# A change to a kernel

A Trainium2 kernel in raw Bass for eight cores. Each change is traced through the code before it is run; then its result is given, and at the end why.

## The inputs

From the reference program:

~~~python
D_MODEL = 2048
BATCH = 4
SEQ = 2048
DEPTH = 2
D_MIX = D_MODEL
D_BRANCH = D_MIX // 4
RWKV_HEAD = 64
RWKV_HEADS = D_BRANCH // RWKV_HEAD
RWKV_LORA_W = 64
RWKV_LORA_A = 64
RWKV_GN_EPS = 64e-5
ATT_HEAD = 64
ATT_Q_HEADS = D_BRANCH // ATT_HEAD
ATT_KV_HEADS = 2
ATT_GROUP = ATT_Q_HEADS // ATT_KV_HEADS
WINDOW = 128
ATT_BLOCK = WINDOW
NEG_INF = -1e30
POOL_WINDOWS = (2, 4, 8, 16)
POOL_GROUPS = len(POOL_WINDOWS)
POOL_CH = D_BRANCH // POOL_GROUPS
SGU_CHUNK = 128
SGU_GROUPS = 4
SGU_CH = D_BRANCH // SGU_GROUPS
LN_EPS = 1e-5
NORM_EPS = 1e-6
A_COLS = 3 * D_BRANCH + RWKV_LORA_W + RWKV_LORA_A
B_COLS = D_BRANCH + 2 * ATT_KV_HEADS * ATT_HEAD
C_COLS = D_BRANCH
D_COLS = 2 * D_BRANCH
G_COLS = D_MIX
D_IN = A_COLS + B_COLS + C_COLS + D_COLS + G_COLS
SPLITS = (A_COLS, A_COLS + B_COLS, A_COLS + B_COLS + C_COLS, A_COLS + B_COLS + C_COLS + D_COLS)
def setup_inputs(seed: int = 0) -> dict:
    key = jax.random.key(seed)
    ks = jax.random.split(key, 24)
    L = DEPTH
    nrm = lambda k, shape, s: jax.random.normal(k, shape, jnp.float32) * s
    return {
        'x': nrm(ks[0], (BATCH, SEQ, D_MODEL), 1.0),
        'pre_norm_w': 1.0 + nrm(ks[1], (L, D_MODEL), 0.02),
        'post_norm_w': 1.0 + nrm(ks[2], (L, D_MODEL), 0.02),
        'w_in': nrm(ks[3], (L, D_MODEL, D_IN), D_MODEL ** -0.5),
        'shift_mu': jax.random.uniform(ks[4], (L, A_COLS), jnp.float32),
        'rwkv_w0': jax.random.uniform(ks[5], (L, D_BRANCH), jnp.float32, -4.0, 1.0),
        'rwkv_w_up': nrm(ks[6], (L, RWKV_LORA_W, D_BRANCH), 0.1),
        'rwkv_a0': nrm(ks[7], (L, D_BRANCH), 0.1),
        'rwkv_a_up': nrm(ks[8], (L, RWKV_LORA_A, D_BRANCH), 0.1),
        'rwkv_k_k': 0.85 + nrm(ks[9], (L, D_BRANCH), 0.02),
        'rwkv_k_a': 1.0 + nrm(ks[10], (L, D_BRANCH), 0.02),
        'rwkv_r_k': nrm(ks[11], (L, RWKV_HEADS, RWKV_HEAD), 0.1),
        'rwkv_ln_w': 1.0 + nrm(ks[12], (L, D_BRANCH), 0.02),
        'rwkv_ln_b': nrm(ks[13], (L, D_BRANCH), 0.02),
        'attn_sinks': nrm(ks[14], (L, ATT_Q_HEADS), 0.5),
        'pool_w': nrm(ks[15], (L, POOL_GROUPS, POOL_CH, POOL_CH), POOL_CH ** -0.5),
        'pool_scale': 1.0 + nrm(ks[16], (L, D_BRANCH), 0.02),
        'sgu_norm_w': 1.0 + nrm(ks[17], (L, D_BRANCH), 0.02),
        'sgu_w': nrm(ks[18], (L, SGU_GROUPS, SGU_CHUNK, SGU_CHUNK), 0.5 * SGU_CHUNK ** -0.5),
        'sgu_b': 1.0 + nrm(ks[19], (L, SGU_GROUPS, SGU_CHUNK), 0.02),
        'w_out': nrm(ks[20], (L, D_MIX, D_MODEL), D_MIX ** -0.5),
    }
~~~

## The kernel

This version passes the check below. Parts that the changes do not touch are left out, as marked.

~~~python
import contextlib
import numpy as np
import ml_dtypes
import concourse.bass as bass
import concourse.mybir as mybir
from concourse.bass_utils import run_bass_kernel_spmd
F32 = mybir.dt.float32
BF16 = mybir.dt.bfloat16
AF = mybir.ActivationFunctionType
ALU = mybir.AluOpType
AX = mybir.AxisListType
D = 2048
SEQ = 2048
TB = 512
C0 = -0.6065306597126334
GN_EPS = 64e-5
LN_EPS = 1e-5
NORM_EPS = 1e-6
L = 2
NEG = -1e30
UNITS = [("F", 0, 0), ("F", 1, 0), ("F", 2, 0), ("S", 0, 1), ("F", 3, 0), ("S", 1, 1), ("R", 2, 1), ("R", 3, 1)]
NU = len(UNITS)
ROWS = {0: (0, 1024), 1: (1024, 2048)}
def lay(u):
    return UNITS[u][2]
def full(u):
    return UNITS[u][0] != "S"
def unit(kinds, block, layer):
    return [u for u in range(NU) if UNITS[u][0] in kinds and UNITS[u][1:] == (block, layer)][0]
def beside_light(u):
    return u >= 0 and u + 1 < NU and not full(u + 1)
def first(u):
    return u == 0
def before(u, par=False, layer=False):
    for v in range(u - 1, -1, -1):
        if (lay(v) == lay(u)) if layer else (full(v) and (not par or (u - v) % 2 == 0)):
            return v
    return -1
NT = 72
NW = 3
GCOLS = {}
# ... lines 42 to 58 left out
for _g, _cols in group_cols().items():
    GCOLS[_g] = (_c, len(_cols))
    _c += len(_cols)
NCOL = _c
for _i in range(8):
    GCOLS["O%d" % _i] = (256 * _i, 256)
GNAMES = list(GCOLS)
FULL_ONLY = ("gn1", "gn2", "yt", "ldo", "o1", "o2", "o3", "S", "T", "V", "OT", "kp", "bd", "pm", "dn", "sg", "zp")
CHAIN = ("hb", "z0", "sv", "post")
def ok(u):
    return 0 <= u < NU
def window(w):
    s = [[] for _ in range(NT)]
    small = [[] for _ in range(NT)]
    def put(t, u, *stage):
        if ok(u) and (full(u) or stage[0] not in FULL_ONLY):
            (s if stage[0] in CHAIN else small)[t].append((stage[0], u) + stage[1:])
# ... lines 76 to 98 left out
        for i, at in enumerate((5, 6, 7)):
            put(t + at, u, "pb", p, i)
        put(t + 8 + 2 * (w < 0 and p == 0), u, "pc", p)
    put(49 if w >= 0 else 48, w + 1, "lo")
    back, light = ok(w - 1) and full(w - 1), ok(w) and not full(w)
    gat = ok(w - 1) and UNITS[w - 1][0] == "R"
    if light:
        post = ((33, 40, 41, 42), (33, 42, 43, 44), (44, 44, 45, 46), (46, 46, 47, 48))
    else:
        post = ((20, 26, 27, 28), (20, 28, 29, 30), (29 + 2 * gat, 30, 31, 32 + gat), (31 + 2 * gat, 32, 33, 34 + gat))
    for i, (a, b, c, d) in enumerate(post):
        put(a, w - 1, "ldo", i)
        put(b, w - 1, "o1", i)
        put(c, w - 1, "o2", i)
        put(d, w - 1, "o3", i)
    gat = ok(w + 1) and UNITS[w + 1][0] == "R"
    if w < 0:
        pre = ((33, 34, 35, 37), (33, 36, 37, 39), (33, 38, 39, 41), (33, 40, 41, 43))
# ... lines 117 to 144 left out
WORK = {"z0": 512, "sv": 1280, "post": 1536, "ltrb": 1024, "akrk": 1024, "lt": 512, "tk": 768, "yt": 256, "lora": 1024, "pc": 520, "S": 1024,
        "T": 1024, "V": 1024, "OT": 512, "n3": 2048, "bd": 1024, "pm": 512, "sg": 512}
CHUNK = 8192
def dense(w):
    back, light = ok(w - 1) and full(w - 1), ok(w) and not full(w)
    gat = ok(w + 1) and UNITS[w + 1][0] == "R"
    r = lambda t: t if back else 0
    d = [(w, "A2a", 2, 0, 5), (w, "A2b", 1, 0, 9), (w - 1, "GA1", 2, 3, 5), (w, "A3a", 2, 10, 14), (w, "A3b", 1, 10, 18)]
    d += [(w - 1, "O%d" % i, 2, 6, 39 if light else 25) for i in range(8)]
    d += [(w, "X1", 2, 0, 25)] * first(w)
    d += [(w, "Q0", 2, r(26), 29), (w, "Q1", 2, r(26), 30), (w, "C0", 2, r(31), 34), (w, "C1", 2, r(31), 35), (w, "V0", 2, r(35), 40), (w, "V1", 2, r(35), 42),
          (w, "U0", 2, r(35), 47), (w, "U1", 2, r(35), 49)]
    d += [(w + 1, "X0", 2, 33 if light else 47 + gat, 48), (w + 1, "A0a", 2, 50, 52), (w + 1, "A0b", 1, 50, 55), (w + 1, "A1a", 2, 57 if w < 0 else 56, 60), (w + 1, "A1b", 1, 57 if w < 0 else 56, 63)]
    d += [(w, "GA0", 2, 39, 71), (w, "GC0", 2, 45, 71), (w, "GC1", 2, 45, 71), (w + 1, "X1", 2, 33 if light else 48, 71)][:4 if w >= 0 else 3]
    d += [(w, g, 2, 57, 71) for g in ("GD0", "GD1")] + [(w, g, 2, 66, 71) for g in ("GB0", "GB1")]
    return [x for x in d if ok(x[0])]
def parts(u, g, c):
    if full(u):
        return [CHUNK // 4] * 4
    if (g, c) == ("X0", 0) or g[0] == "A" and (g[2], c) != ("a", 0):
        return [CHUNK // 4] * 4
    last = UNITS[u][1] == 1
    if g[0] == "A":
        return [16] if last else []
    if g[0] == "X":
        return [1024, 1024] if last else []
    if g[0] == "C" and c == 1:
        return [2048, 2048] if last else []
    return []
def deal(w, s, small):
    todo = []
    for u, g, cnt, lo, hi in dense(w):
        for c in range(cnt):
            n = parts(u, g, c)
            todo += [(lo, hi, n[i], u, g, c, i, len(n)) for i in range(len(n))]
    used = [sum(WORK.get(st[0], 0) for st in s[t] + small[t]) for t in range(NT)]
    total = sum(x[2] for x in todo)
    level = 0
    while sum(max(0, level - x) for x in used) < total:
        level += 64
    given = aim = 0
    last = None
    for t in range(NT):
        aim += max(0, level - used[t])
        due = 0
        for hi in sorted({x[1] for x in todo}):
            due = max(due, sum(x[2] for x in todo if x[1] <= hi) / (max(hi, t) - t + 1))
        amount = max(due, aim - given)
        mine, got = [], 0
        while todo:
            x = min((x for x in todo if x[0] <= t), key=lambda x: (x[3:5] != last, x[1]), default=None)
            if x is None or got + x[2] / 2 > amount and min(y[1] for y in todo) > t:
                break
            todo.remove(x)
            last = x[3:5]
            got += x[2]
            mine.append(x)
        given += got
        line = []
        for x in mine:
            line.append([("mm",) + x[3:]])
            if x[6] == x[7] - 1:
                line[-1].append(("ch",) + x[3:6])
        rest = small[t]
        n, m = len(line), len(rest)
        for i in range(max(n, m)):
            for y in line[i * n // max(n, m):(i + 1) * n // max(n, m)]:
                s[t] += y
            s[t] += rest[i * m // max(n, m):(i + 1) * m // max(n, m)]
    assert not todo, (w, todo)
    return s
STAGES = [st for w in range(-1, NU + 1) for sl in window(w) for st in sl]
JL = list(dict.fromkeys((st[1], st[2]) for st in STAGES if st[0] == "mm"))
J = {ug: j for j, ug in enumerate(JL)}
FIRST_ONLY = ("X0", "A0a", "A0b", "A1a", "A1b")
FIRST = {}
for _j, (_u, _g) in enumerate(JL):
    FIRST.setdefault((lay(_u), _g), _j)
KEPT = dict(FIRST)
for _g in FIRST_ONLY:
    KEPT[0, _g] = J[1, _g]
FIRSTC, LASTC, LASTIN = {}, {}, {}
for st in STAGES:
    if st[0] == "ch":
        FIRSTC.setdefault((st[1], st[2]), st[3])
        LASTC[st[1], st[2]] = st[3]
        if st[2][0] != "O":
            LASTIN[st[1]] = st[1:]
BANK, LASTUSE = {}, {}
def deal_banks():
    users, out = [], {}
    for n, st in enumerate(STAGES):
        if st[0] == "mm":
            if st[4] == 0:
                users.append((n, ("ch",) + st[1:4]))
        elif st[0] == "ch":
            out[st] = n
        else:
            mine = []
            if st[0] in ("S", "T", "V", "OT", "bd", "pm", "sg"):
                mine = [st]
            elif st[0] == "lora":
                mine = [("LW",) + st[1:], ("LA",) + st[1:]]
            elif st[0] == "pc":
                mine = [("SS",) + st[1:]] + ([("BO",) + st[1:]] if full(st[1]) else [])
            elif st[0] == "n3":
                mine = [("NT",) + st[1:] + (h,) for h in range(2)]
            for x in mine:
                users.append((n, x))
                out[x] = n
    held = [None] * 3
    for n, x in users:
        b = min(range(3), key=lambda b: -1 if held[b] is None else out[held[b]])
        assert held[b] is None or out[held[b]] <= n, (x, held)
        BANK[x], LASTUSE[x] = b, held[b]
        held[b] = x
deal_banks()
GATES = [st[1:] for st in STAGES if st[0] == "ch" and st[2][0] == "G"]
GN = {x: n for n, x in enumerate(GATES)}
CB = {}
# ... lines 265 to 269 left out
NCB = _o
MU, W0, A0, KK, KA, RK, PSC, SNW, LNW, LNB = 0, 13, 17, 21, 25, 29, 33, 37, 41, 45
NPC = 49
OMU, OKA, NKK, MUF, HKK = 0, 13, 17, 21, 34
NDC = 38
# ... lines 275 to 278 left out
    def put(name, v):
        cb[:, slice(*CB[name])] = v
# ... lines 281 to 313 left out
class Sig:
    def __init__(self, nc, stack, name, by=1):
        self.name = name
        self.by = by
        self.sem = stack.enter_context(nc.semaphore("s_" + name))
        self.n = 0
        self.at = {}
    def hit(self, *step):
        self.n += self.by
        self.at[step] = self.n
        return self.sem, self.by
    def mark(self, *step):
        self.at[step] = self.n
class Queue:
    def __init__(self, e):
        self.e = e
        self.past = {}
    def wait_ge(self, sig, *step):
        n = sig.at.get(step, 0)
        if n > self.past.get(sig.name, 0):
            self.e.wait_ge(sig.sem, n)
            self.past[sig.name] = n
class Dry:
    def __getattr__(self, name):
        return lambda *a, **k: self
def prevG(u, g):
    return (u, g - 1) if g else (u - 1, 7)
def nextG(u, g):
    return (u, g + 1) if g < 7 else (u + 1, 0)
def prevP(u, p):
    return (u, p - 1) if p else (u - 1, 3)
def build():
    nc = bass.Bass("TRN2", target_bir_lowering=False)
    stack = contextlib.ExitStack()
    def din(name, shape, dt=F32):
        return nc.dram_tensor(name, list(shape), dt, kind="ExternalInput").ap()
# ... lines 350 to 368 left out
    out_d = nc.dram_tensor("out", [1024, D], F32, kind="ExternalOutput").ap()
    wsc = nc.dram_tensor("wsc", [L, len(GNAMES), 128, 16 * 256], BF16).ap()
    xs_d = [nc.dram_tensor("xs%d" % i, [1024, D], F32).ap() for i in range(2)]
    def sb(name, shape, dt=F32, stk=stack):
        return stk.enter_context(nc.sbuf_tensor("s_" + name, list(shape), dt))
    hT = [sb("hT%d" % i, [128, 16, TB], BF16) for i in range(2)]
    yT = sb("yT", [128, 16, TB], BF16)
    wbuf = [sb("wbuf%d" % i, [128, 16 * 256], BF16) for i in range(NW)]
# ... lines 377 to 402 left out
    AR = [sb("AR%d" % p, [128, 4, 2, 128], BF16) for p in range(4)]
    BT = [sb("BT%d" % p, [128, TB], BF16) for p in range(4)]
    KT = [sb("KT%d" % p, [128, TB], BF16) for p in range(4)]
    vSb = [sb("vSb%d" % p, [128, TB], BF16) for p in range(4)]
    bv = [sb("bv%d" % p, [128, TB], BF16) for p in range(4)]
# ... lines 408 to 413 left out
    LR = [sb("LR%d" % i, [128, 2, 2, 256], BF16) for i in range(2)]
    AKR = [sb("AKR%d" % i, [128, 2, 2, 256], BF16) for i in range(2)]
    L0 = sb("L0", [128, 4, 128], BF16)
    TK = [sb("TK%d" % i, [128, 3, 256], BF16) for i in range(2)]
# ... lines 418 to 439 left out
    sq = sb("sq", [128, TB], BF16)
# ... lines 441 to 446 left out
    PT = [sb("PT%d" % i, [128, 4, 2, 128], BF16) for i in range(2)]
# ... lines 448 to 456 left out
    PS = [stack.enter_context(nc.psum_tensor("ps%d" % i, [128, 512], F32)) for i in range(8)]
    S0, S1, S2, PA, PB = PS[0:5]
    PR = PS[5:8]
    def xin(u, i):
        return o[:, i, :] if u == 0 and i >= 2 else xt[i % 2][:, :]
    def xres(u, i):
        return yT[:, 8 * (i % 2):8 * (i % 2) + 8, :].rearrange("p k t -> p (k t)").bitcast(F32) if beside_light(u) else xt[i % 2][:, :]
    def C_(name, a=0, b=None):
        lo, hi = CB[name]
        return cb[:, lo + a:(hi if b is None else lo + b)]
    def pc(u, off, n=1):
        l = lay(u)
        return pcol[:, l * NPC + off: l * NPC + off + n]
    def dc(u, off, n=1):
        l = lay(u)
        return dcol[:, l * NDC + off: l * NDC + off + n]
    SIGS = []
    def sig(name, by=1):
        s = Sig(nc, stack, name, by)
        SIGS.append(s)
        return s
    p_ch, a_ch, v_ch = sig("pe_chunk"), sig("act_chunk"), sig("dve_chunk")
    p_ln, a_ln, v_ln, g_ln = sig("pe_lane"), sig("act_lane"), sig("dve_lane"), sig("pool_lane")
    p_pr, a_pr, v_pr = sig("pe_prep"), sig("act_prep"), sig("dve_prep")
    p_at, a_at, v_at, g_at = sig("pe_att"), sig("act_att"), sig("dve_att"), sig("pool_att")
    p_nm, a_nm, v_nm, g_nm = sig("pe_norm"), sig("act_norm"), sig("dve_norm"), sig("pool_norm")
# ... lines 483 to 486 left out
    d_w = [sig("dma_w%d" % i, 16) for i in range(NW)]
    d_cast = [sig("dma_cast%d" % i, 16) for i in range(NW)]
    d_scr = [sig("dma_scratch%d" % i, 16) for i in range(NW)]
    d_x = [sig("dma_x%d" % i, 16) for i in range(2)]
    d_xs = [sig("dma_first_x%d" % i, 16) for i in range(2)]
    d_gx = [sig("dma_gather%d" % i, 16) for i in range(2)]
    d_o = [sig("dma_out%d" % i, 16) for i in range(2)]
    d_pw, d_br, d_fb = sig("dma_normw", 16), sig("dma_sgub", 16), sig("dma_bfirst", 16)
    def bank(*user):
        return PR[BANK[user]]
    def wait_bank(q, *user):
        if LASTUSE[user] is None:
            return
        k, a = LASTUSE[user][0], LASTUSE[user][1:]
        if k == "ch":
            if a[1][0] == "A" or a[1:] == ("X0", 0):
                q.wait_ge(v_ch, *a)
            else:
                q.wait_ge(a_ch, *a)
        elif k == "LW":
            q.wait_ge(a_pr, *a, "sgw")
        elif k == "LA":
            q.wait_ge(a_pr, *a, "av")
        elif k == "SS":
            q.wait_ge(v_pr, *a, "bmax")
        elif k == "BO":
            q.wait_ge(v_pr, *a, "bv")
        elif k == "S":
            q.wait_ge(a_at, *a, "x")
# ... lines 516 to 521 left out
        elif k == "NT":
            q.wait_ge(a_nm, *a, "hT")
        elif k == "bd":
            q.wait_ge(a_pl, *a, "pd")
# ... lines 526 to 529 left out
    def wait_yT(q, u):
        v = before(u)
        q.wait_ge(p_ch, v, "O7", 1)
        if beside_light(v):
            for i in (2, 3):
                q.wait_ge(d_o[i % 2], v, i)
    def pe_chunk(q, u, g, c, part, of):
        e = q.e
        j = J[u, g]
        W = GCOLS[g][1]
        wt = wbuf[j % NW][:, 0:16 * W].rearrange("p (k n) -> p k n", k=16)
        if part == 0:
            q.wait_ge(d_cast[j % NW], j)
            q.wait_ge(d_w[j % NW], j)
            if g[0] == "O":
                q.wait_ge(v_ch, u, "GA1", 1)
            else:
                q.wait_ge(a_nm, u, 3, 1, "hT")
            wait_bank(q, "ch", u, g, c)
        P = bank("ch", u, g, c)
        h = hT[u % 2]
# ... lines 551 to 557 left out
        elif not full(u) and (g, c) == ("X1", 1):
            for k in ks:
                mm = e.matmul(P[:, 0:128], lhsT=h[:, k, 384:512], rhs=wt[:, k, 128:256], start=(k == 0), stop=(k == 15))
        elif not full(u) and g[0] == "X" and (g, c) != ("X0", 0):
            for k in ks:
                mm = e.matmul(P[:, 0:128], lhsT=wt[:, k, c * 128:(c + 1) * 128], rhs=h[:, k, 384:512], start=(k == 0), stop=(k == 15))
        elif g[0] in "OCV":
            src = yT if g[0] == "O" else h
            ii, k0 = part // 2, 8 * (part % 2)
            i = 2 * c + ii
            for k in range(k0, k0 + 8):
                mm = e.matmul(P[:, ii * 256:(ii + 1) * 256], lhsT=src[:, k, i * 128:(i + 1) * 128], rhs=wt[:, k, :], start=(k == 0), stop=(k == 15))
        elif (g, c) == ("X1", 1):
            i = part
# ... lines 572 to 576 left out
        if part == of - 1:
            mm.then_inc(*p_ch.hit(u, g, c))
    def pe_prep(q, kind, u, p):
        e, l = q.e, lay(u)
        if kind == "lora":
            q.wait_ge(a_pr, u, "lora")
            q.wait_ge(v_pr, u, "lora")
            q.wait_ge(v_set, "wl")
            cs = slice(p * 128, (p + 1) * 128)
            wait_bank(q, "LW", u, p)
            e.matmul(bank("LW", u, p)[:, :], lhsT=wl[0:64, l, cs], rhs=lora_t[0:64, :], start=True, stop=True).then_inc(*p_pr.hit(u, p, "w"))
            wait_bank(q, "LA", u, p)
            e.matmul(bank("LA", u, p)[:, :], lhsT=wl[64:128, l, cs], rhs=lora_t[64:128, :], start=True, stop=True).then_inc(*p_pr.hit(u, p, "a"))
        elif kind == "pc":
            q.wait_ge(a_pr, u, p, "sq")
            wait_bank(q, "SS", u, p)
            for ch in range(4):
                mm = e.matmul(bank("SS", u, p)[:, ch * 2:ch * 2 + 2], lhsT=sq[:, ch * 128:(ch + 1) * 128], rhs=C_("hsel"), start=True, stop=True)
            mm.then_inc(*p_pr.hit(u, p, "ss"))
            if not full(u):
                p_pr.mark(u, p, "bo")
                return
            q.wait_ge(v_pr, u, p, "rkp")
            wait_bank(q, "BO", u, p)
            e.matmul(bank("BO", u, p)[:, :], lhsT=C_("bones"), rhs=rkp[:, :], start=True, stop=True).then_inc(*p_pr.hit(u, p, "bo"))
    def pe_lane(q, kind, u, g, k=0):
        e = q.e
# ... lines 604 to 608 left out
        G, M = (u, g), prevG(u, g)
# ... lines 610 to 681 left out
        elif kind == "post":
            q.wait_ge(v_ln, G, "Z", 6)
            q.wait_ge(v_ln, G, "TB")
            U = Zt[1]
# ... lines 686 to 695 left out
            N = nextG(u, g)
# ... lines 697 to 711 left out
    def pe_att(q, kind, u, i, g=0, e_=0):
# ... lines 713 to 715 left out
        if kind == "S":
# ... lines 717 to 725 left out
            P = bank("S", u, i, g, e_)
# ... lines 727 to 740 left out
        elif kind == "T":
            q.wait_ge(a_at, u, i, g, 1, "x")
            wait_bank(q, "T", u, i, g)
            P = bank("T", u, i, g)[:, :].bitcast(BF16)
# ... lines 745 to 750 left out
        elif kind == "V":
# ... lines 752 to 754 left out
            P = bank("V", u, i)
# ... lines 756 to 766 left out
        elif kind == "OT":
            q.wait_ge(v_at, u, i, "ot")
            wait_bank(q, "OT", u, i)
            P = bank("OT", u, i)[:, :].bitcast(BF16)
# ... lines 771 to 773 left out
    def pe_norm(q, u, i):
        q.wait_ge(v_nm, u, i, "xn")
        xb = xin(u, i).bitcast(BF16)
        for h in range(2):
            wait_bank(q, "NT", u, i, h)
            P = bank("NT", u, i, h)[:, :].bitcast(BF16)
            for k in range(8):
                c0 = (h * 8 + k) * 128
                mm = q.e.transpose(P[:, k * 128:(k + 1) * 128], xb[:, c0:c0 + 128], C_("ident"))
            mm.then_inc(*p_nm.hit(u, i, h))
    def pe_pool(q, kind, u, g):
        e, l = q.e, lay(u)
        if kind == "bd":
            q.wait_ge(a_ch, u, "C1", 1)
            wait_bank(q, "bd", u, g)
            P = bank("bd", u, g)
# ... lines 790 to 814 left out
    def pe_sgu(q, u, g):
        e, l = q.e, lay(u)
        q.wait_ge(v_sg, u, 3, "vn")
        q.wait_ge(v_set, "wsT1")
        wait_bank(q, "sg", u, g)
        for i in range(4):
            mm = e.matmul(bank("sg", u, g)[:, i * 128:(i + 1) * 128], lhsT=vtok[:, i, g * 128:(g + 1) * 128], rhs=wsT[:, l, g, :], start=True, stop=True)
        mm.then_inc(*p_sg.hit(u, g))
# ... lines 823 to 825 left out
        for st in STAGES:
# ... lines 827 to 841 left out
    def shift_of(g, c):
        if g == "X0":
            return 12, tr
        p = int(g[1])
        return (8 + p, tv) if g[2] == "b" else ((p, tr), (4 + p, tk_))[c]
    def act_chunk(q, u, g, c):
        e, par = q.e, u % 2
        P = bank("ch", u, g, c)
# ... lines 850 to 909 left out
    def act_prep(q, kind, u, p=0, half=0):
# ... lines 911 to 940 left out
        elif kind == "pb" and half == 0:
            q.wait_ge(v_ch, u, "A%da" % p, 1)
            q.wait_ge(p_pr, pp[0], pp[1], "ss")
            e.activation(out=sq[:, :], in_=tk_[:, :], func=AF.Square, scale=pc(u, KK + p)).then_inc(*a_pr.hit(u, p, "sq"))
    def act_lane(q, kind, u, g, k=0):
        e = q.e
        b = g % 2
        G, M = (u, g), prevG(u, g)
# ... lines 949 to 963 left out
    def act_att(q, kind, u, i, g=0, e_=0):
        e = q.e
        alone = first(u) and i == 0
        if kind == "S":
            P = bank("S", u, i, g, e_)
# ... lines 969 to 995 left out
    def act_norm(q, kind, u, i):
        e = q.e
        if kind in ("n1", "o1"):
            if kind == "n1":
                q.wait_ge(d_xs[i % 2] if u == 0 and i >= 2 else d_x[i % 2], u, i, "n")
                q.wait_ge(d_gx[i % 2], u, i, "n")
                if u > 1:
                    q.wait_ge(p_ch, *LASTIN[u - 2])
                src = xin(u, i)
                n = i
            else:
                q.wait_ge(a_ch, u, "O7", 1)
                src = o[:, i, :]
                n = 4 + i
            q.wait_ge(v_nm, u - 1 if kind == "n1" else before(u), i, kind)
            if kind == "o1" and beside_light(u):
                q.wait_ge(a_nm, u, i - 1, "o1")
                q.wait_ge(p_at, u, 3, 1, 1, "S")
                junk = qTb[:, :, :].rearrange("p c (k t) -> p (c k) t", k=4)
            else:
                junk = hT[u % 2][:, :, i * 128:(i + 1) * 128]
            e.activation(out=junk, in_=src.rearrange("p (k t) -> p k t", k=16), func=AF.Square, scale=float(D) ** -0.5,
                         accum_out=nsm[:, n, 0:1]).then_inc(*a_nm.hit(u, i, kind))
        elif kind == "n3":
            for h in range(2):
                q.wait_ge(p_nm, u, i, h)
                q.wait_ge(a_nm, u, i, "n1")
                e.copy(out=hT[u % 2][:, h * 8:(h + 1) * 8, i * 128:(i + 1) * 128],
                       in_=bank("NT", u, i, h)[:, :].bitcast(BF16).rearrange("p (k t) -> p k t", k=8)).then_inc(*a_nm.hit(u, i, h, "hT"))
    def act_prog(q):
        q.wait_ge(d_cst, "all")
        for st in STAGES:
# ... lines 1028 to 1044 left out
    def dve_set(q):
        e = q.e
        q.wait_ge(d_cst, "all")
        for l in range(L):
            o0, d0 = l * NPC, l * NDC
            e.tensor_scalar(out=dcol[:, d0 + OMU:d0 + OMU + 13], in0=pcol[:, o0 + MU:o0 + MU + 13], scalar1=-1.0, scalar2=1.0, op0=ALU.mult, op1=ALU.add)
            e.tensor_scalar(out=dcol[:, d0 + OKA:d0 + OKA + 4], in0=pcol[:, o0 + KA:o0 + KA + 4], scalar1=-0.5, scalar2=1.0, op0=ALU.mult, op1=ALU.add)
            e.tensor_scalar(out=dcol[:, d0 + HKK:d0 + HKK + 4], in0=pcol[:, o0 + KK:o0 + KK + 4], scalar1=0.5, scalar2=None, op0=ALU.mult).then_inc(*v_set.hit("ka%d" % l))
            q.wait_ge(v_set, "ka%d" % l)
            for c0, c1 in ((W0, W0 + 8), (KA, KA + 4)):
                e.tensor_scalar(out=pcol[:, o0 + c0:o0 + c1], in0=pcol[:, o0 + c0:o0 + c1], scalar1=0.5, scalar2=None, op0=ALU.mult)
            e.tensor_scalar(out=dcol[:, d0 + NKK:d0 + NKK + 4], in0=pcol[:, o0 + KK:o0 + KK + 4], scalar1=-1.0, scalar2=None, op0=ALU.mult)
        e.tensor_scalar(out=dcol[:, NDC + MUF:NDC + MUF + 13], in0=pcol[:, NPC + MU:NPC + MU + 13], scalar1=flag[:, 0:1], scalar2=None, op0=ALU.mult)
        e.tensor_scalar(out=nsk[:, :], in0=sk[:, :], scalar1=-1.0, scalar2=None, op0=ALU.mult).then_inc(*v_set.hit("cols"))
        q.wait_ge(v_set, "cols")
    def dve_stage(q):
        e = q.e
        q.wait_ge(d_stg, "all")
        e.tensor_copy(out=poolw[:].rearrange("p l g n -> p l (g n)"), in_=stg[1][:]).then_inc(*v_set.hit("poolw"))
        for l in range(L):
            e.tensor_tensor(out=wsT[:, l, :, :].rearrange("p g i -> p (g i)"), in0=stg[2][:, l, :], in1=triu[:, :], op=ALU.mult).then_inc(*v_set.hit("wsT%d" % l))
    def dve_chunk(q, u, g, c):
        e, l = q.e, lay(u)
        P = bank("ch", u, g, c)
        if not full(u) and g[0] == "A" and g[2] == "a" and c == 0:
            ci = int(g[1])
            q.wait_ge(p_ch, u, g, c)
            e.tensor_copy(out=carry[:, l, ci:ci + 1], in_=P[:, 0:1]).then_inc(*v_ch.hit(u, g, c))
        elif g[0] == "A" or (g, c) == ("X0", 0):
# ... lines 1074 to 1104 left out
    def dve_prep(q, kind, u, p=0, half=0):
# ... lines 1106 to 1166 left out
    def dve_lane(q, kind, u, g, k=0):
# ... lines 1168 to 1171 left out
        G, M = (u, g), prevG(u, g)
# ... lines 1173 to 1228 left out
        elif kind == "gn1":
            M = M if full(M[0]) else (before(u), 7)
# ... lines 1231 to 1242 left out
        elif kind == "gn2":
            M = M if full(M[0]) else (before(u), 7)
# ... lines 1245 to 1250 left out
        elif kind == "yt":
            q.wait_ge(p_ln, G, "yt")
            q.wait_ge(v_pr, u, pr[1], "bv")
            for pi in range(2):
                p = pr[pi]
# ... lines 1256 to 1258 left out
    def dve_att(q, kind, u, i, g=0, e_=0):
# ... lines 1260 to 1285 left out
    def dve_norm(q, kind, u, i):
        e = q.e
        if kind in ("n1", "o1"):
            n = i if kind == "n1" else 4 + i
            q.wait_ge(a_nm, u, i, kind)
            q.wait_ge(g_nm, u - 1 if kind == "n1" else before(u), i, kind)
            e.tensor_scalar(out=nsm[:, n, 2:3], in0=nsm[:, n, 0:1], scalar1=NORM_EPS, scalar2=None, op0=ALU.add)\
                .then_inc(*v_nm.hit(u, i, kind))
        elif kind == "n2":
            q.wait_ge(g_nm, u, i, "n1")
            q.wait_ge(d_pw, u, "pre")
            q.wait_ge(a_nm, u, i, "n1")
            e.scalar_tensor_tensor(out=xin(u, i).bitcast(BF16)[:, 0:D], in0=xin(u, i), scalar=nsm[:, i, 3:4], in1=pw[:, :], op0=ALU.mult, op1=ALU.mult)\
                .then_inc(*v_nm.hit(u, i, "xn"))
        elif kind == "o2":
            q.wait_ge(g_nm, u, i, "o1")
            q.wait_ge(d_pw, u, "post")
            e.scalar_tensor_tensor(out=o[:, i, :], in0=o[:, i, :], scalar=nsm[:, 4 + i, 3:4], in1=pw[:, :], op0=ALU.mult, op1=ALU.mult)\
                .then_inc(*v_nm.hit(u, i, "o2"))
        elif kind == "o3":
            q.wait_ge(v_nm, u, i, "o2")
            q.wait_ge(d_x[i % 2], u, i, "o")
            q.wait_ge(d_gx[i % 2], u, i, "o")
            e.tensor_tensor(out=xres(u, i), in0=xres(u, i), in1=o[:, i, :], op=ALU.add).then_inc(*v_nm.hit(u, i, "o3"))
    def dve_prog(q):
        e = q.e
        dve_set(q)
        q.wait_ge(g_set, "state")
        for st in STAGES:
            kind, a = st[0], st[1:]
            if kind == "ch":
                dve_chunk(q, *a)
            elif st == ("lo", 0):
                dve_prep(q, kind, *a)
                q.wait_ge(d_wl, "all")
                e.tensor_copy(out=wl[:], in_=stg[0][:]).then_inc(*v_set.hit("wl"))
            elif st == ("akrk", 0, 0):
                dve_lane(q, kind, *a)
                dve_stage(q)
            elif kind in ("lo", "pa", "pb", "pc"):
                dve_prep(q, kind, *a)
            elif kind in ("ltrb", "akrk", "tk", "hb", "sv", "post", "gn1", "gn2", "yt"):
                dve_lane(q, kind, *a)
            elif kind in ("S", "V"):
                dve_att(q, kind, *a)
            elif kind in ("n1", "n2", "o1", "o2", "o3"):
                dve_norm(q, kind, *a)
            elif kind == "pm":
                u, g = a
                q.wait_ge(p_pl, u, g, "pm")
                wait_yT(q, u)
                e.tensor_scalar(out=yT[:, 8 + g, :], in0=bank("pm", u, g)[:, :], scalar1=pc(u, PSC + g), scalar2=None, op0=ALU.mult).then_inc(*v_pl.hit(u, g, "y"))
            elif kind == "dn" and a[2] == 0:
                u, i = a[:2]
                q.wait_ge(a_ch, u, "V1", i // 2)
                q.wait_ge(v_sg, *((u, i - 1, "mv") if i else (before(u), 3, "vn")))
                e.bn_stats(out=dst6[:, :], in_=vraw[:, i, :]).then_inc(*v_sg.hit(u, i, "st"))
                q.wait_ge(v_sg, u, i, "st")
                e.bn_aggr(out=dmv[:, i, :], in_=dst6[:, :]).then_inc(*v_sg.hit(u, i, "mv"))
                q.wait_ge(v_sg, u, i, "mv")
                q.wait_ge(g_sg, before(u), i)
                e.tensor_scalar(out=dve_[:, i:i + 1], in0=dmv[:, i, 1:2], scalar1=LN_EPS, scalar2=None, op0=ALU.add).then_inc(*v_sg.hit(u, i, "ve"))
            elif kind == "dn":
                u, i = a[:2]
                q.wait_ge(g_sg, u, i)
                q.wait_ge(v_nm, before(u), 3, "o3")
                e.tensor_scalar(out=vtok[:, i, :], in0=vraw[:, i, :], scalar1=dmv[:, i, 0:1], scalar2=drs[:, i:i + 1], op0=ALU.subtract, op1=ALU.mult)\
                    .then_inc(*v_sg.hit(u, i, "vn"))
            elif kind == "sg":
                u, g = a
                q.wait_ge(p_sg, u, g)
                q.wait_ge(d_br, u)
                q.wait_ge(p_pl, u, 3, "bd")
                q.wait_ge(v_sg, u, g - 1, "y")
                e.scalar_tensor_tensor(out=sT[:, :].rearrange("p (i t) -> p i t", i=4), in0=bank("sg", u, g)[:, :].rearrange("p (i t) -> p i t", i=4),
                                       scalar=pc(u, SNW + g), in1=brep[:, g:g + 1, :].to_broadcast([128, 4, 128]), op0=ALU.mult, op1=ALU.add)\
                    .then_inc(*v_sg.hit(u, g, "s"))
                q.wait_ge(v_sg, u, g, "s")
                q.wait_ge(a_ch, u, "U%d" % (g // 2), g % 2)
                wait_yT(q, u)
                e.tensor_tensor(out=yT[:, 12 + g, :], in0=sT[:, :], in1=ug[g][:, :], op=ALU.mult).then_inc(*v_sg.hit(u, g, "y"))
    def pool_cast(q, j):
        if j >= len(JL):
            return
        u, g = JL[j]
        l = lay(u)
        if not FIRST[l, g] <= j <= KEPT[l, g]:
            return
        if j >= NW:
            q.wait_ge(p_ch, *JL[j - NW], LASTC[JL[j - NW]])
            q.wait_ge(d_scr[j % NW], j - NW)
        c0, W = GCOLS[g]
        src = (wout_d if g[0] == "O" else win_d)[l, :, 16 * c0:16 * (c0 + W)]
        q.e.dma_start(out=wbuf[j % NW][:, 0:16 * W], in_=src).then_inc(*d_cast[j % NW].hit(j))
    def pool_prog(q):
        e = q.e
# ... lines 1382 to 1387 left out
        for st in STAGES:
# ... lines 1389 to 1405 left out
            elif kind == "gn1":
                G = a
                M = prevG(*G)
# ... lines 1409 to 1416 left out
            elif kind == "kp":
                u, l = a[0], lay(a[0])
                q.wait_ge(p_at, u, 0, "V")
                q.wait_ge(a_ch, u, "X1", 1)
                e.tensor_copy(out=vprev[:, l, :], in_=vcur[u % 2][:, 3, :])
                e.tensor_copy(out=kprev[:, l, :, :], in_=kcur[u % 2][:, :, 384:512]).then_inc(*g_at.hit(u, "kp"))
            elif kind == "zp":
                u, l = a[0], lay(a[0])
                q.wait_ge(p_pl, u, 3, "bd")
                q.wait_ge(a_ch, u, "C1", 1)
                e.tensor_copy(out=zprev[:, l, :], in_=ztok[:, 3, :]).then_inc(*g_pl.hit(u, "zp"))
            elif kind in ("ldo", "ldn"):
                u, i = a
                if UNITS[u][0] == "R":
                    x_wait(q, kind, u, i)
                    r0 = UNITS[u][1] - 2
                    for v in (unit("F", r0, 0), unit("F", r0 + 2, 0)):
                        q.wait_ge(d_o[i % 2], v, i)
                    q.wait_ge(d_cst, "all")
                    e.indirect_dma_start(out=xres(u, i) if kind == "ldo" else xin(u, i), out_offset=None, in_=xs_d[r0][:, :], in_offset=bass.IndirectOffsetOnAxis(ap=idx[:, i:i + 1], axis=0))\
                        .then_inc(*d_gx[i % 2].hit(u, i, kind[2]))
    def sp_load(q, j):
        if j >= len(JL):
            return
        u, g = JL[j]
        l = lay(u)
        f = KEPT[l, g]
        if j <= f:
            return
        W = GCOLS[g][1]
        q.wait_ge(p_ch, *JL[j - NW], LASTC[JL[j - NW]])
        q.wait_ge(d_scr[j % NW], j - NW)
        q.wait_ge(d_scr[f % NW], f)
        q.e.dma_start(out=wbuf[j % NW][:, 0:16 * W], in_=wsc[l, GNAMES.index(g), :, 0:16 * W]).then_inc(*d_w[j % NW].hit(j))
    def rows(d, r, i):
        return d[r * TB + i * 128:r * TB + (i + 1) * 128, :]
    def x_wait(q, kind, u, i):
        if kind == "ldo" and beside_light(u):
            if i < 2:
                q.wait_ge(p_ch, u, "O7", 1)
            else:
                q.wait_ge(d_o[i % 2], u, i - 2)
        elif kind == "ldo":
            if i < 2:
                q.wait_ge(p_pr, u + 1, 3, "bo")
                q.wait_ge(a_pr, u + 1, 3, "sq")
                q.wait_ge(v_pr, u + 1, 3, "bv")
                q.wait_ge(p_nm, u + 1, 3, 1)
            else:
                q.wait_ge(d_o[i % 2], u, i - 2)
        else:
            if i < 2:
                if not beside_light(u - 2):
                    q.wait_ge(d_o[i % 2], u - 2, i + 2)
                q.wait_ge(v_pr, u - 1, 3, "bv")
                q.wait_ge(p_pr, u - 1, 3, "bo")
                q.wait_ge(p_nm, u - 1, 3, 1)
            else:
                q.wait_ge(p_nm, u, i - 2, 1)
    def sp_first(q):
        e = q.e
        for i in range(4):
            e.dma_start(out=xin(0, i), in_=rows(x_d, 0, i)).then_inc(*(d_x if i < 2 else d_xs)[i % 2].hit(0, i, "n"))
            if i == 0:
                for tl, src in ((pcol, pcol_d[:, :]), (sk, sink_d[0:1, :].partition_broadcast(128)), (flag, flag_d[:, :]), (idx, idx_d[:, :]), (distF, distF_d[:, :])):
                    e.dma_start(out=tl[:], in_=src).then_inc(*d_cst.hit())
                d_cst.mark("all")
                e.dma_start(out=pw[:], in_=prew_d[0:1, :].partition_broadcast(128)).then_inc(*d_pw.hit(0, "pre"))
# ... lines 1485 to 1489 left out
    def sp_stage(q):
        e = q.e
        q.wait_ge(d_cast[0], 0)
        for l in range(L):
            for out, in_ in ((stg[1][:, l, :].rearrange("p (g d) -> p g d", g=4), poolw_d[l].rearrange("g c d -> c g d")),
                             (stg[2][:, l, :].rearrange("p (g d) -> p g d", g=4), sguwT_d[l].rearrange("g j i -> j g i"))):
                e.dma_start(out=out, in_=in_).then_inc(*d_stg.hit())
        e.dma_start(out=triu[:], in_=tril_d[:, :]).then_inc(*d_stg.hit())
        d_stg.mark("all")
    def sp_prog(q):
        e = q.e
        sp_first(q)
        for st in STAGES:
            kind, a = st[0], st[1:]
            if kind == "ch":
                u, g, c = a
                l, j = lay(u), J[u, g]
                if j == 0 and c == FIRSTC[u, g]:
                    sp_stage(q)
                if c == FIRSTC[u, g] and KEPT[l, g] == j:
                    W = GCOLS[g][1]
                    q.wait_ge(d_cast[j % NW], j)
                    e.dma_start(out=wsc[l, GNAMES.index(g), :, 0:16 * W], in_=wbuf[j % NW][:, 0:16 * W]).then_inc(*d_scr[j % NW].hit(j))
                if c == LASTC[u, g]:
                    sp_load(q, j + NW)
            elif kind in ("ldo", "ldn") and st[:2] != ("ldn", 0):
                u, i = a
                l = lay(u)
                if i == 0 and kind == "ldo":
                    q.wait_ge(v_nm, u + 2 if beside_light(u) else u + 1, 3, "xn")
                    q.wait_ge(v_nm, before(u), 3, "o2")
                    e.dma_start(out=pw[:], in_=postw_d[l:l + 1, :].partition_broadcast(128)).then_inc(*d_pw.hit(u, "post"))
                elif i == 0:
                    q.wait_ge(v_nm, u - 3, 3, "o2")
# ... lines 1524 to 1527 left out
                if UNITS[u][0] != "R":
# ... lines 1529 to 1531 left out
                    if l:
                        src = rows(xs_d[b % 2], b // 2, i)
                        q.wait_ge(d_o[i % 2], unit("F", b, 0), i)
                    dst = xres(u, i) if kind == "ldo" else xin(u, i)
                    e.dma_start(out=dst, in_=src).then_inc(*d_x[i % 2].hit(u, i, kind[2]))
            elif kind == "o3":
                u, i = a
                q.wait_ge(v_nm, u, i, "o3")
                b = UNITS[u][1]
                e.dma_start(out=rows(out_d, b - 2, i) if lay(u) else rows(xs_d[b % 2], b // 2, i), in_=xres(u, i)).then_inc(*d_o[i % 2].hit(u, i))
            elif kind == "z0" and a[1] == 0 and full(a[0]):
                u, l = a[0], lay(a[0])
# ... lines 1544 to 1554 left out
        for i in range(2):
            q.wait_ge(d_o[i], NU - 1, 2 + i)
    progs = [pe_prog, act_prog, dve_prog, pool_prog, sp_prog]
    for prog in progs:
# ... lines 1559 to 1563 left out
        def _(eng):
            pe_prog(Queue(eng))
        @block.scalar
        def _(eng):
            act_prog(Queue(eng))
        @block.vector
        def _(eng):
            dve_prog(Queue(eng))
        @block.gpsimd
        def _(eng):
            pool_prog(Queue(eng))
        @block.sync
        def _(eng):
            sp_prog(Queue(eng))
    stack.close()
    return nc
_CACHE = {}
def host_layout(inputs):
# ... lines 1582 to 1607 left out
    shared["triu4"] = np.tile(np.triu(np.ones((128, 128), np.float32)), (1, 4))
# ... lines 1609 to 1629 left out
~~~

## The check

Each version is built for the chip and then run in the instruction-level simulator with its race detector on. The run must end, and the outputs must be finite and agree with the reference within bounds. A version can fail by a data race, a semaphore race, a deadlock, NaN or inf, wrong values, a read of memory that it has not written, or a refusal by the build. The simulator fills memory that was never written with NaN and refuses most reads of bytes that still belong to an earlier tile.

## Change 1, to the kernel above

~~~diff
--- before.py
+++ after.py
@@ -63,6 +63,10 @@
 for _i in range(8):
     GCOLS["O%d" % _i] = (256 * _i, 256)
 GNAMES = list(GCOLS)
+for _i in range(5):
+    GCOLS["P%d" % _i] = GCOLS["O%d" % _i]
+def weights(g):
+    return "O" + g[1] if g[0] == "P" else g
 FULL_ONLY = ("gn1", "gn2", "yt", "ldo", "o1", "o2", "o3", "S", "T", "V", "OT", "kp", "bd", "pm", "dn", "sg", "zp")
 CHAIN = ("hb", "z0", "sv", "post")
 def ok(u):
@@ -102,12 +106,17 @@
     put(49 if w >= 0 else 48, w + 1, "lo")
     back, light = ok(w - 1) and full(w - 1), ok(w) and not full(w)
     gat = ok(w - 1) and UNITS[w - 1][0] == "R"
-    if light:
+    if w == NU:
+        post = ((None, 14, 15, 16), (None, 16, 17, 18), (None, 27, 28, 29), (None, 28, 29, 30))
+    elif light:
         post = ((33, 40, 41, 42), (33, 42, 43, 44), (44, 44, 45, 46), (46, 46, 47, 48))
     else:
         post = ((20, 26, 27, 28), (20, 28, 29, 30), (29 + 2 * gat, 30, 31, 32 + gat), (31 + 2 * gat, 32, 33, 34 + gat))
     for i, (a, b, c, d) in enumerate(post):
-        put(a, w - 1, "ldo", i)
+        if w < NU:
+            put(a, w - 1, "ldo", i)
+        if w == NU - 1:
+            put(36 + i, w, "ldo", i)
         put(b, w - 1, "o1", i)
         put(c, w - 1, "o2", i)
         put(d, w - 1, "o3", i)
@@ -150,7 +159,11 @@
     gat = ok(w + 1) and UNITS[w + 1][0] == "R"
     r = lambda t: t if back else 0
     d = [(w, "A2a", 2, 0, 5), (w, "A2b", 1, 0, 9), (w - 1, "GA1", 2, 3, 5), (w, "A3a", 2, 10, 14), (w, "A3b", 1, 10, 18)]
-    d += [(w - 1, "O%d" % i, 2, 6, 39 if light else 25) for i in range(8)]
+    if w < NU:
+        d += [(w - 1, "O%d" % i, 2, 6, 39 if light else 25) for i in range(8)]
+    else:
+        d += [(w - 1, "O%d" % i, (0,), 6, 12) for i in range(8)]
+        d += [(w - 1, g, (1,), 13, 25) for g in ("O5", "O6", "O7", "P0", "P1", "P2", "P3", "P4")]
     d += [(w, "X1", 2, 0, 25)] * first(w)
     d += [(w, "Q0", 2, r(26), 29), (w, "Q1", 2, r(26), 30), (w, "C0", 2, r(31), 34), (w, "C1", 2, r(31), 35), (w, "V0", 2, r(35), 40), (w, "V1", 2, r(35), 42),
           (w, "U0", 2, r(35), 47), (w, "U1", 2, r(35), 49)]
@@ -174,7 +187,7 @@
 def deal(w, s, small):
     todo = []
     for u, g, cnt, lo, hi in dense(w):
-        for c in range(cnt):
+        for c in range(cnt) if isinstance(cnt, int) else cnt:
             n = parts(u, g, c)
             todo += [(lo, hi, n[i], u, g, c, i, len(n)) for i in range(len(n))]
     used = [sum(WORK.get(st[0], 0) for st in s[t] + small[t]) for t in range(NT)]
@@ -219,7 +232,7 @@
 FIRST_ONLY = ("X0", "A0a", "A0b", "A1a", "A1b")
 FIRST = {}
 for _j, (_u, _g) in enumerate(JL):
-    FIRST.setdefault((lay(_u), _g), _j)
+    FIRST.setdefault((lay(_u), weights(_g)), _j)
 KEPT = dict(FIRST)
 for _g in FIRST_ONLY:
     KEPT[0, _g] = J[1, _g]
@@ -228,7 +241,7 @@
     if st[0] == "ch":
         FIRSTC.setdefault((st[1], st[2]), st[3])
         LASTC[st[1], st[2]] = st[3]
-        if st[2][0] != "O":
+        if st[2][0] not in "OP":
             LASTIN[st[1]] = st[1:]
 BANK, LASTUSE = {}, {}
 def deal_banks():
@@ -460,6 +473,8 @@
     def xin(u, i):
         return o[:, i, :] if u == 0 and i >= 2 else xt[i % 2][:, :]
     def xres(u, i):
+        if u == NU - 1 and i >= 2:
+            return hT[(u + 1) % 2][:, 8 * (i % 2):8 * (i % 2) + 8, :].rearrange("p k t -> p (k t)").bitcast(F32)
         return yT[:, 8 * (i % 2):8 * (i % 2) + 8, :].rearrange("p k t -> p (k t)").bitcast(F32) if beside_light(u) else xt[i % 2][:, :]
     def C_(name, a=0, b=None):
         lo, hi = CB[name]
@@ -490,6 +505,7 @@
     d_x = [sig("dma_x%d" % i, 16) for i in range(2)]
     d_xs = [sig("dma_first_x%d" % i, 16) for i in range(2)]
     d_gx = [sig("dma_gather%d" % i, 16) for i in range(2)]
+    d_gl = [sig("dma_last_x%d" % i, 16) for i in range(2)]
     d_o = [sig("dma_out%d" % i, 16) for i in range(2)]
     d_pw, d_br, d_fb = sig("dma_normw", 16), sig("dma_sgub", 16), sig("dma_bfirst", 16)
     def bank(*user):
@@ -541,7 +557,7 @@
         if part == 0:
             q.wait_ge(d_cast[j % NW], j)
             q.wait_ge(d_w[j % NW], j)
-            if g[0] == "O":
+            if g[0] in "OP":
                 q.wait_ge(v_ch, u, "GA1", 1)
             else:
                 q.wait_ge(a_nm, u, 3, 1, "hT")
@@ -561,8 +577,8 @@
         elif not full(u) and g[0] == "X" and (g, c) != ("X0", 0):
             for k in ks:
                 mm = e.matmul(P[:, 0:128], lhsT=wt[:, k, c * 128:(c + 1) * 128], rhs=h[:, k, 384:512], start=(k == 0), stop=(k == 15))
-        elif g[0] in "OCV":
-            src = yT if g[0] == "O" else h
+        elif g[0] in "OPCV":
+            src = yT if g[0] in "OP" else h
             ii, k0 = part // 2, 8 * (part % 2)
             i = 2 * c + ii
             for k in range(k0, k0 + 8):
@@ -1004,7 +1020,7 @@
                 src = xin(u, i)
                 n = i
             else:
-                q.wait_ge(a_ch, u, "O7", 1)
+                q.wait_ge(a_ch, u, *(("O7", 1) if u < NU - 1 else ("O7", 0) if i < 2 else ("P4", 1)))
                 src = o[:, i, :]
                 n = 4 + i
             q.wait_ge(v_nm, u - 1 if kind == "n1" else before(u), i, kind)
@@ -1305,7 +1321,7 @@
         elif kind == "o3":
             q.wait_ge(v_nm, u, i, "o2")
             q.wait_ge(d_x[i % 2], u, i, "o")
-            q.wait_ge(d_gx[i % 2], u, i, "o")
+            q.wait_ge(d_gl[i % 2] if u == NU - 1 and i >= 2 else d_gx[i % 2], u, i, "o")
             e.tensor_tensor(out=xres(u, i), in0=xres(u, i), in1=o[:, i, :], op=ALU.add).then_inc(*v_nm.hit(u, i, "o3"))
     def dve_prog(q):
         e = q.e
@@ -1369,7 +1385,7 @@
             return
         u, g = JL[j]
         l = lay(u)
-        if not FIRST[l, g] <= j <= KEPT[l, g]:
+        if not FIRST[l, weights(g)] <= j <= KEPT[l, weights(g)]:
             return
         if j >= NW:
             q.wait_ge(p_ch, *JL[j - NW], LASTC[JL[j - NW]])
@@ -1434,24 +1450,32 @@
                         q.wait_ge(d_o[i % 2], v, i)
                     q.wait_ge(d_cst, "all")
                     e.indirect_dma_start(out=xres(u, i) if kind == "ldo" else xin(u, i), out_offset=None, in_=xs_d[r0][:, :], in_offset=bass.IndirectOffsetOnAxis(ap=idx[:, i:i + 1], axis=0))\
-                        .then_inc(*d_gx[i % 2].hit(u, i, kind[2]))
+                        .then_inc(*(d_gl if u == NU - 1 and kind == "ldo" and i >= 2 else d_gx)[i % 2].hit(u, i, kind[2]))
     def sp_load(q, j):
         if j >= len(JL):
             return
         u, g = JL[j]
         l = lay(u)
-        f = KEPT[l, g]
+        f = KEPT[l, weights(g)]
         if j <= f:
             return
         W = GCOLS[g][1]
         q.wait_ge(p_ch, *JL[j - NW], LASTC[JL[j - NW]])
         q.wait_ge(d_scr[j % NW], j - NW)
         q.wait_ge(d_scr[f % NW], f)
-        q.e.dma_start(out=wbuf[j % NW][:, 0:16 * W], in_=wsc[l, GNAMES.index(g), :, 0:16 * W]).then_inc(*d_w[j % NW].hit(j))
+        q.e.dma_start(out=wbuf[j % NW][:, 0:16 * W], in_=wsc[l, GNAMES.index(weights(g)), :, 0:16 * W]).then_inc(*d_w[j % NW].hit(j))
     def rows(d, r, i):
         return d[r * TB + i * 128:r * TB + (i + 1) * 128, :]
     def x_wait(q, kind, u, i):
-        if kind == "ldo" and beside_light(u):
+        if kind == "ldo" and u == NU - 1 and i < 2:
+            q.wait_ge(d_o[i % 2], u - 1, i + 2)
+            q.wait_ge(p_pr, u, 3, "bo")
+            q.wait_ge(a_pr, u, 3, "sq")
+            q.wait_ge(v_pr, u, 3, "bv")
+        elif kind == "ldo" and u == NU - 1:
+            q.wait_ge(p_ch, *LASTIN[u - 1])
+            q.wait_ge(a_nm, u - 1, 3, "o1")
+        elif kind == "ldo" and beside_light(u):
             if i < 2:
                 q.wait_ge(p_ch, u, "O7", 1)
             else:
@@ -1506,7 +1530,7 @@
                 l, j = lay(u), J[u, g]
                 if j == 0 and c == FIRSTC[u, g]:
                     sp_stage(q)
-                if c == FIRSTC[u, g] and KEPT[l, g] == j:
+                if c == FIRSTC[u, g] and KEPT[l, weights(g)] == j:
                     W = GCOLS[g][1]
                     q.wait_ge(d_cast[j % NW], j)
                     e.dma_start(out=wsc[l, GNAMES.index(g), :, 0:16 * W], in_=wbuf[j % NW][:, 0:16 * W]).then_inc(*d_scr[j % NW].hit(j))
~~~

### Trace

1. The diff in order:
 - New groups P0..P4 in `GCOLS`, added after `GNAMES`; `weights` maps Pn to On.
 - `window`: a post table for w == 8; the `ldo` of unit 7 moves to window 7, t=36..39.
 - `dense`: the O chunks of the last unit are split into c=0 (t 6..12) and c=1 (t 13..25). `deal` accepts tuples.
 - `FIRST` is keyed by `weights`; `LASTIN` skips P.
 - `xres(7, i>=2)` becomes a view of `hT[0]`. New semaphores `d_gl[0..1]`.
 - `pe_chunk` takes P like O. `o1` of unit 7 waits on O7/0 or P4/1. `o3` and the gather use `d_gl` for i>=2.
 - `pool_cast`, `sp_load` and the `wsc` store use `weights`. `x_wait` gains two branches.

2. Names and weights. `GNAMES = list(GCOLS)` runs before the P entries, so `GNAMES.index(weights(g))` finds O0..O4. In layer 1 the first O user is unit 6, since `parts` gives a unit of kind S no O parts. So `FIRST[1,"O0"] = KEPT[1,"O0"] = J[6,"O0"]`, which is below `J[7,"P0"]`. `pool_cast` returns for P and no store is made. `sp_load` reads `wsc` after `d_scr[f % NW]`. A P buffer therefore gets the bytes of On from scratch that is already written.

3. Run `deal(8)`. GA1 goes first, then O0..O7 c=0, four parts of 2048 each. At t=12 the break needs `min(y[1] ...) > t`, so all c=0 parts are out by t=12. At t=13 `last` is (7,"O7"), and the key prefers the same group: O7 c=1 comes first, then O5, O6, P0..P4 by list order. By t=25 the same break condition empties `todo`, so the assert holds. P4 c=1 is the last chunk.

4. Does the three-slot weight ring survive that order? With j(O5)=a, O6=a+1, O7=a+2, the P groups are a+3..a+7. `LASTC` of O0..O4 is 0, so their loads advance normally; O5, O6 and O7 have `LASTC`=1 and hold all three slots through c=1. When O7 c=1 finishes first, SP issues `sp_load(a+5)`, which is P2, into O7's slot after `p_ch` (O7,1). Then O5 releases P0 and O6 releases P1. PE uses P0, P1, P2 after waiting on `d_w` for each. Each slot has one load at a time, and each load stage precedes its consumer in STAGES. No cycle forms here.

5. The banks. `deal_banks` keys on ("ch",u,g,c), and P behaves as a new user. `wait_bank` sends it to `a_ch`. Whether `act_chunk` evacuates a P chunk into the right columns of `o` is in left-out lines; with `int(g[1])` the number matches, but nothing printed decides it. The same holds for any walk over `GCOLS` in `host_layout`.

6. The `o1` waits. c covers row tiles i = 2c+ii, so i=0,1 need c=0 of O0..O7, whose last is O7/0. For i=2,3 all c=1 are needed, and P4/1 is last by step 3. `a_ch` counts in ACT's order, and that queue is strict FIFO by the Trainium skill's PSUM page. `o1` stands at t=14, 16, 27, 28, past t=12 and t=25. Junk goes to `hT[1]`, whose last PE reader is GA1, and the PE matmuls complete in order before the O7 chunk that is waited on. That suspicion is shut.

7. Gathers for i=0,1 into `xt`. Unit 6 uses `xt` in window 7 with `gat` true: `o3` at t=28, 30, 33, 35. Unit 7's `ldo` at t=36, 37 waits `d_o[i % 2]` (6, i+2): the last output read of that slot is complete. The transposes of unit 7 out of `xt` finished before unit 6 loaded, by `p_nm` (7,3,1) in unit 6's own branch. The prep waits "bo", "sq", "bv" of unit 7 replace the u+1 set. There is no unit 8 to load into `xt`. The wait steps all belong to stages due earlier, as unit 6's own `ldo` at t=20 already needs them.

8. Gathers for i=2,3 into `hT[0]`. `hT[:, 8:16, :]` holds 8*512*2 = 8192 bytes, 2048 fp32, so two disjoint halves. Readers of `hT[0]` are unit 6's input chunks; `LASTIN[6]` is GA1 c=1 in window 7, t<=5. Writers are the `o1` junk of unit 6, last at i=3, t=32; `a_nm` (6,3,"o1") counts past all four. Could unit 8's `n3` write it? No such unit exists. Unit 7 uses `hT[1]` for input and junk. The region is free.

9. Semaphores. `d_gx[0]` carries (7,0) and nothing after; (7,2) could be in flight with it, and it is on `d_gl[0]`, whose only increment it is. `o3` picks the same semaphore by the same condition. Before (7,0) is issued, `d_o` (6,2) follows `o3`, which waited on `d_gx` (6,2). So no wait on `d_gx` can be met by two gathers.

10. `d_o[0]`: outputs (7,0) and (7,2) may now overlap, since the old load wait on (7,0) is gone. Is there a wait that a mix could meet? The only one after them is `q.wait_ge(d_o[i], NU - 1, 2 + i)`, which asks for the total of all increments, so both must land. `d_cst` and `d_stg` are gathered in the same way, and the sum leaves nothing ambiguous. The two outputs read different memory, `xt` and `hT[0]`.

11. `pw`. SP reloads the post weights at `ldo(7,0)`, t=36 of window 7, after `v_nm` (6,3,"o2") at t=33. The u+1 wait names unit 8 and yields 0. All pre-norm reads of unit 7 preceded unit 6's post load through `v_nm` (7,3,"xn"). Nothing else writes `pw` before `o2` of unit 7, so the bytes stay right.

12. Other readers of "O7": `wait_yT` uses units up to `before(7)` = 6, unchanged. Lane work and GA1 keep guarding `yT` in `pe_chunk`, where P joins O. `o[:, 0:2, :]` is read by DVE while ACT writes rows 2 and 3, which are disjoint.

13. Weighing. No printed line shows a fault. The riskiest access is the gather into `hT[0]` while unit 7 still runs; the waits on `LASTIN[6]` and `a_nm` (6,3,"o1") close it. The remaining doubt is a test for "O" in the hidden `act_chunk` or `host_layout`. The forecast is that the run ends with agreeing values.

Verdict before the run: it passes the check (chance of passing: 80 in 100).

### Result

The version passed the check.

## Why change 1 passed

A near version failed with a semaphore race:

~~~text
SemaphoreRace: DVE (I-31896) waits for semaphore $144 s_dma_gather0 >= 112, which can be met by Pool (I-32448) (incremented it to 112) and also by Pool (I-32453) (incremented it to 128): on hardware the wait may pass after either.
~~~

From that version to this one:

~~~diff
--- before.py
+++ after.py
@@ -108,5 +108,5 @@
     gat = ok(w - 1) and UNITS[w - 1][0] == "R"
     if w == NU:
-        post = ((2, 14, 15, 16), (2, 16, 17, 18), (3, 27, 28, 29), (3, 28, 29, 30))
+        post = ((None, 14, 15, 16), (None, 16, 17, 18), (None, 27, 28, 29), (None, 28, 29, 30))
     elif light:
         post = ((33, 40, 41, 42), (33, 42, 43, 44), (44, 44, 45, 46), (46, 46, 47, 48))
@@ -114,5 +114,8 @@
         post = ((20, 26, 27, 28), (20, 28, 29, 30), (29 + 2 * gat, 30, 31, 32 + gat), (31 + 2 * gat, 32, 33, 34 + gat))
     for i, (a, b, c, d) in enumerate(post):
-        put(a, w - 1, "ldo", i)
+        if w < NU:
+            put(a, w - 1, "ldo", i)
+        if w == NU - 1:
+            put(36 + i, w, "ldo", i)
         put(b, w - 1, "o1", i)
         put(c, w - 1, "o2", i)
@@ -503,4 +506,5 @@
     d_xs = [sig("dma_first_x%d" % i, 16) for i in range(2)]
     d_gx = [sig("dma_gather%d" % i, 16) for i in range(2)]
+    d_gl = [sig("dma_last_x%d" % i, 16) for i in range(2)]
     d_o = [sig("dma_out%d" % i, 16) for i in range(2)]
     d_pw, d_br, d_fb = sig("dma_normw", 16), sig("dma_sgub", 16), sig("dma_bfirst", 16)
@@ -1318,5 +1322,5 @@
             q.wait_ge(v_nm, u, i, "o2")
             q.wait_ge(d_x[i % 2], u, i, "o")
-            q.wait_ge(d_gx[i % 2], u, i, "o")
+            q.wait_ge(d_gl[i % 2] if u == NU - 1 and i >= 2 else d_gx[i % 2], u, i, "o")
             e.tensor_tensor(out=xres(u, i), in0=xres(u, i), in1=o[:, i, :], op=ALU.add).then_inc(*v_nm.hit(u, i, "o3"))
     def dve_prog(q):
@@ -1447,5 +1451,5 @@
                     q.wait_ge(d_cst, "all")
                     e.indirect_dma_start(out=xres(u, i) if kind == "ldo" else xin(u, i), out_offset=None, in_=xs_d[r0][:, :], in_offset=bass.IndirectOffsetOnAxis(ap=idx[:, i:i + 1], axis=0))\
-                        .then_inc(*d_gx[i % 2].hit(u, i, kind[2]))
+                        .then_inc(*(d_gl if u == NU - 1 and kind == "ldo" and i >= 2 else d_gx)[i % 2].hit(u, i, kind[2]))
     def sp_load(q, j):
         if j >= len(JL):
@@ -1464,5 +1468,10 @@
         return d[r * TB + i * 128:r * TB + (i + 1) * 128, :]
     def x_wait(q, kind, u, i):
-        if kind == "ldo" and u == NU - 1 and i >= 2:
+        if kind == "ldo" and u == NU - 1 and i < 2:
+            q.wait_ge(d_o[i % 2], u - 1, i + 2)
+            q.wait_ge(p_pr, u, 3, "bo")
+            q.wait_ge(a_pr, u, 3, "sq")
+            q.wait_ge(v_pr, u, 3, "bv")
+        elif kind == "ldo" and u == NU - 1:
             q.wait_ge(p_ch, *LASTIN[u - 1])
             q.wait_ge(a_nm, u - 1, 3, "o1")
~~~

The change gives unit 7's row tiles 2 and 3 a home in `hT[0]`. In `x_wait` their gathers therefore wait only for unit 6 (`LASTIN[u - 1]` and `a_nm` "o1"), no longer for `d_o[i % 2]` of (7, i-2). In the first kernel that wait ordered gather (7,0), its `o3` and its output before gather (7,2).

Without it, both gathers can be in flight. The near version put both on `d_gx[0]`. Each hit adds 16, and units 6 and 7 make eight hits there: four "n" and four "o". The last two are (7,0,"o") at 112 and (7,2,"o") at 128. These match the message's 112 and 128, and the only DVE wait on `d_gx` in the printed code is in `o3`, so I-31896 belongs to `o3` of (7,0), and the two Pool instructions are those gathers.

This version sends (7,2) and (7,3) to `d_gl` and makes `o3` choose by the same test, `u == NU - 1 and i >= 2`. Each `d_gl` semaphore then has one increment, and (7,0) is the last on `d_gx[0]`.

The rule that a wait must not be meetable by either of two unordered increments comes from the message. The Trainium skill's DMA page gives the chip's reason: engines finish separately, so a later DMA can fill an earlier one's count. The chip was not run.

The trace in hindsight. The forecast was right. Step 9 decided it: (7,2) is on `d_gl[0]`, "whose only increment it is", and `d_o` (6,2) orders the earlier gather before (7,0). The fault that step 9 rules out is the one that the near version's run shows. The reason that closes step 7 covers only the prep waits: the outputs of (6,2) and (6,3) come after t=20, at t=33 and t=35, still before the loads that wait for them.

Step 10 also holds: the final wait asks for the full total of `d_o`.

Step 5 left open how `act_chunk` and `host_layout` treat P groups, and step 12's account of the writes to `o` rests on the same left-out code. The pass settles, for this simulator run, that P chunks give agreeing values.

To carry over. When a load gets its own buffer and loses the wait that ran it after an earlier load, check whether both still increment one semaphore, and that the consumer picks the new semaphore by the same condition as the DMA.
